# A change to a kernel

A Trainium2 kernel in Tile for eight cores. Each change is traced through the code before it is run; then its result is given, and at the end why.

## The inputs

From the reference program:

~~~python
D_MODEL = 1024
BATCH = 1
SEQ = 256
DEPTH = 1
EPS = 1e-6
ROPE_THETA = 10000.0
Q_BLOCK = 128
A_HEADS = 8
A_HEAD_DIM = 64
A_WIDTH = A_HEADS * A_HEAD_DIM
MOBA_BLOCK = 256
MOBA_TOPK = 3
B_HEADS = 8
B_NOPE = 64
B_ROPE = 32
B_QK = B_NOPE + B_ROPE
B_V = 64
B_Q_RANK = 384
B_KV_RANK = 256
B_WIDTH = B_HEADS * B_V
D_FF = 4 * D_MODEL
IN_SPLITS = (A_WIDTH, A_WIDTH, A_WIDTH, B_Q_RANK, B_KV_RANK, B_ROPE, D_MODEL, D_MODEL)
IN_WIDTH = sum(IN_SPLITS)
kernel_name = "hybrid_gated_moba_mla_block"
_drawn_inputs = setup_float32
def setup_float32(seed: int = 0) -> dict:
    key = jax.random.key(0)
    ks = jax.random.split(key, 15)
    def dense(k, fan_in, shape):
        return jax.random.normal(k, shape, jnp.float32) * fan_in ** -0.5
    def gain(k, shape):
        return 1.0 + 0.02 * jax.random.normal(k, shape, jnp.float32)
    return {
        "x": jax.random.normal(ks[0], (BATCH, SEQ, D_MODEL), jnp.float32),
        "g_mix": gain(ks[1], (DEPTH, D_MODEL)),
        "w_in": dense(ks[2], D_MODEL, (DEPTH, D_MODEL, IN_WIDTH)),
        "b_gate": 0.02 * jax.random.normal(ks[3], (DEPTH, 2, D_MODEL), jnp.float32),
        "g_cq": gain(ks[4], (DEPTH, B_Q_RANK)),
        "w_q_up": dense(ks[5], B_Q_RANK, (DEPTH, B_Q_RANK, B_HEADS * B_QK)),
        "g_ckv": gain(ks[6], (DEPTH, B_KV_RANK)),
        "w_kv_up": dense(ks[7], B_KV_RANK, (DEPTH, B_KV_RANK, B_HEADS * (B_NOPE + B_V))),
        "w_o_a": dense(ks[8], A_WIDTH, (DEPTH, A_WIDTH, D_MODEL)),
        "w_o_b": dense(ks[9], B_WIDTH, (DEPTH, B_WIDTH, D_MODEL)),
        "w_out": dense(ks[10], D_MODEL, (DEPTH, D_MODEL, D_MODEL)),
        "g_mlp": gain(ks[11], (DEPTH, D_MODEL)),
        "w_ff1": dense(ks[12], D_MODEL, (DEPTH, D_MODEL, D_FF)),
        "w_ff2": dense(ks[13], D_FF, (DEPTH, D_FF, D_MODEL)),
        "g_final": gain(ks[14], (D_MODEL,)),
    }
def setup_float32(seed=0):
    import zlib
    import numpy as np
    out = dict(_drawn_inputs(seed))
    spreads = {}
    factors = {'g_mix': 8.0, 'b_gate': 8.0, 'g_cq': 8.0, 'g_ckv': 8.0, 'g_mlp': 9.054, 'g_final': 8.278}
    for name, (base, spread) in spreads.items():
        noise = np.random.default_rng([zlib.crc32(name.encode()), seed]).standard_normal(out[name].shape)
        drawn = base * np.exp(spread * noise) if base else spread * noise
        out[name] = jnp.asarray(drawn.astype(out[name].dtype))
    for name, factor in factors.items():
        out[name] = (out[name] * factor).astype(out[name].dtype)
    return out
def setup_inputs():
    return {k: jnp.asarray(v).astype(jnp.bfloat16) for k, v in setup_float32(0).items()}
~~~

## The kernel

This version passes the check below. Lines that stand in the diff are not repeated here, as marked.

~~~python
import numpy as np
import ml_dtypes
import concourse.bass as bass
from concourse import mybir
AF = mybir.ActivationFunctionType
OP = mybir.AluOpType
X = mybir.AxisListType.X
BF = mybir.dt.bfloat16
F32 = mybir.dt.float32
H16 = mybir.dt.float16
EPS = 1e-6
ALL = ("core_a", "core_b", "hbm")
GROUPS = [list(range(8))]
def input_shard_spec():
    col = (None, None, ALL)
    return {
        "w_q_up": col,
        "w_kv_up": col,
        "w_o_a": col,
        "w_o_b": col,
        "w_out": col,
        "w_ff1": col,
        "w_ff2": (None, ALL, None),
    }
def _tables():
    pos = np.arange(256, dtype=np.float32)
    def cs(half):
        inv = np.power(np.float32(10000.0), -np.arange(half, dtype=np.float32) / np.float32(half))
        ang = pos[None, :] * inv[:, None].astype(np.float32)
        return np.cos(ang).astype(np.float32), np.sin(ang).astype(np.float32)
    c, s = cs(32)
    ta1 = np.concatenate([c * 0.125, c * 0.125, c, c], 0)
    ta2 = np.concatenate([s * 0.125, -s * 0.125, s, -s], 0)
    c, s = cs(16)
    tabb = np.concatenate([np.ones((64, 256), np.float32), c, c, -s, s], 0)
    p = np.arange(128)
    swap64 = (p[None, :] == (p[:, None] // 64) * 64 + (p[:, None] % 64 + 32) % 64).astype(np.float32)
    i, j = np.arange(32)[:, None], np.arange(64)[None, :] % 32
# ... lines 39 to 48 stand in the diff
    q = np.arange(16)
    fsel = np.zeros((16, 66), np.float32)
    fsel[:, 0:64] = (q % 2)[:, None]
    fsel[:, 64], fsel[:, 65] = 1 - q % 2, q % 2
    return cfa, cfb, krc, ssel, fsel
def kernel(tc, ins, outs):
    nc = tc.nc
    out = outs[0]
    cfa_d, cfb_d, krc_d, ssel_d, fsel_d = (nc.inline_tensor(t, name=f"const{i}") for i, t in enumerate(_tables()))
    w_in = ins["w_in"][0].rearrange("(k p) c -> p k c", p=128)
    V, S, G, P = nc.vector, nc.scalar, nc.gpsimd, nc.tensor
    SP = nc.sync
    TK = (slice(0, 128), slice(128, 256))
    def hold(inst, after):
        tc.add_manual_dep(inst.ins, after.ins.name, mybir.DependencyInfo(mybir.DependencyClass.Sync, mybir.DependencyReason.DATA), reason="load behind an exchange")
    with tc.manual_schedule(), tc.sbuf_pool(name="sb", bufs=1) as sb, tc.psum_pool(name="ps", bufs=1) as pp:
        def T(shape, dt, name):
            return sb.tile(shape, dt, name=name)
        def bank(i, name, shape=(128, 512), dt=F32):
            return pp.tile(list(shape), dt, name=name, tag=f"bank{i}")
        x2 = T([128, 2, 1024], BF, "x2")
        xin = ins["x"][0].rearrange("(t p) d -> p t d", p=128)
        SP.dma_start(out=x2[:, 0, :], in_=xin[:, 0, :])
        S.dma_start(out=x2[:, 1, :], in_=xin[:, 1, :])
        S.preload_act_table_set("natural_log_exp_and_others")
        grow = T([8, 128], BF, "grow")
        S.dma_start(out=grow[:], in_=ins["g_mix"][0].rearrange("(k p) -> k p", p=128))
        spid = SP.partition_id()
        gpid = G.partition_id()
        zer = T([128, 512], BF, "zer")
        V.memset(zer[:], 0.0)
        grow2 = T([32, 128], BF, "grow2")
        V.memset(grow2[:], 0.0)
        epsc = T([128, 1], F32, "epsc")
        V.memset(epsc[:], EPS)
        onesb = T([128, 128], BF, "onesb")
        V.memset(onesb[:], 1.0)
        ident = T([128, 128], BF, "ident")
        mask = T([128, 128], BF, "mask")
        G.affine_select(out=ident[:], in_=onesb[:], pattern=[[1, 128]], base=0, channel_multiplier=-1, compare_op=OP.is_equal, fill=0.0)
# ... lines 89 to 95 stand in the diff
            for _ in range(n):
                P.matmul(wps[:, 0:w], zer[:, 0:128], zer[:, 0:w], start=True, stop=True)
        G.dma_start(out=grow2[0:4, 0:80], in_=ins["g_cq"][0][0:320].rearrange("(k p) -> k p", p=80))
        G.dma_start(out=grow2[4:5, 0:64], in_=ins["g_cq"][:, 320:384])
        G.dma_start(out=grow2[4:5, 64:80], in_=ins["g_ckv"][:, 0:16])
# ... lines 101 to 108 stand in the diff
        G.dma_start(out=fsel[:], in_=fsel_d[:, :])
        wcs = T([128, 8, 128], BF, "wcs")
        V.memset(wcs[:, :, 80:96], 0.0)
        SP.dma_start(out=wcs[:, :, 0:80], in_=w_in[:, :, bass.ds(spid * 80 + 1536, 80)])
        SP.dma_start(out=wcs[:, :, 96:128], in_=w_in[:, :, 2176:2208])
        wqk = T([128, 8, 128], BF, "wqk")
        SP.dma_start(out=wqk[:, :, 0:64], in_=w_in[:, :, bass.ds(spid * 64, 64)])
        SP.dma_start(out=wqk[:, :, 64:128], in_=w_in[:, :, bass.ds(spid * 64 + 512, 64)])
        krc_t = T([128, 256], H16, "krc_t")
        SP.dma_start(out=krc_t[96:128, :], in_=krc_d[:, :])
        cfa = T([128, 1024], H16, "cfa")
        SP.dma_start(out=cfa[:], in_=cfa_d[:, :])
        ta1, ta2, tabb = (cfa[:, i * 256:(i + 1) * 256] for i in range(3))
        swap64, krm = cfa[:, 768:896], cfa[:, 896:1024]
        wv = T([128, 8, 64], BF, "wv")
        SP.dma_start(out=wv[:], in_=w_in[:, :, bass.ds(spid * 64 + 1024, 64)])
        wqu0 = T([128, 5, 96], BF, "wqu0")
        SP.dma_start(out=wqu0[0:80, 0:4, :], in_=ins["w_q_up"][0][0:320].rearrange("(s p) c -> p s c", p=80))
        SP.dma_start(out=wqu0[0:64, 4, :], in_=ins["w_q_up"][0][320:384])
        wkv0 = T([128, 4, 128], BF, "wkv0")
        SP.dma_start(out=wkv0[64:80, 0, :], in_=ins["w_kv_up"][0][0:16])
        SP.dma_start(out=wkv0[0:80, 1:4, :], in_=ins["w_kv_up"][0][16:256].rearrange("(s p) c -> p s c", p=80))
        ssx = T([128, 4], F32, "ssx")
        junk = T([128, 512], BF, "junk")
        junk2 = T([128, 512], BF, "junk2")
        vx = T([128, 2], F32, "vx")
        lnx = T([128, 2], F32, "lnx")
        rx = T([128, 2], F32, "rx")
        hn = T([128, 2, 1024], H16, "hn")
        gp = T([128, 8], F32, "gp")
        xT = T([128, 8, 256], H16, "xT")
        gps = bank(0, "gps", (128, 1024), BF)
        warm(8)
        P.transpose(gps[:, 0:8], grow[:], ident[0:8, 0:8])
        for t in range(2):
            S.activation(junk[:], x2[:, t, 0:512], AF.Square, accum_out=ssx[:, 2 * t:2 * t + 1])
            xv = x2[:, t, 512:1024]
            V.scalar_tensor_tensor(junk2[:], xv, 1.0, xv, OP.mult, OP.mult, accum_out=ssx[:, 2 * t + 1:2 * t + 2])
        V.tensor_copy(gp[:], gps[:, 0:8])
        V.tensor_tensor(vx[:], ssx[:, 0:4:2], ssx[:, 1:4:2], OP.add)
        S.activation(lnx[:], vx[:], AF.Ln, bias=epsc[:], scale=1.0 / 1024)
        S.activation(rx[:], lnx[:], AF.Exp, scale=-0.5)
        V.tensor_scalar_mul(hn[:, 0, :], x2[:, 0, :], rx[:, 0:1])
        S.activation(hn[:, 1, 512:1024], x2[:, 1, 512:1024], AF.Copy, scale=rx[:, 1:2])
        V.tensor_scalar_mul(hn[:, 1, 0:512], x2[:, 1, 0:512], rx[:, 1:2])
        for t in range(2):
            td = bank(1 + 2 * t, "xtd", (128, 8, 128), H16)
            ta = bank(2 + 2 * t, "xta", (128, 8, 128), H16)
            for k in range(5, 8):
                P.transpose(ta[:, k, :], hn[:, t, k * 128:(k + 1) * 128], idh[:])
            for k in range(5):
                P.transpose(td[:, k, :], hn[:, t, k * 128:(k + 1) * 128], idh[:])
            for k in range(5, 8):
                S.activation(xT[:, k, TK[t]], ta[:, k, :], AF.Copy, scale=gp[:, k:k + 1])
            V.tensor_tensor(xT[:, 0:5, TK[t]], td[:, 0:5, :], gp[:, 0:5].unsqueeze(2).to_broadcast([128, 5, 128]), OP.mult)
        csall = T([80, 8, 256], H16, "csall")
        stall = T([16, 256], F32, "stall")
# ... lines 166 to 174 stand in the diff
                return (i, n, dst, cc.last_trigger)
            def recv(h):
                cc.wait_inc(cc.sems[h[0]], h[1], acquire=[h[2]])
            cs = T([128, 256], H16, "cs")
            for t in range(2):
                csp = bank(5 + t, "csp")
                for k in (5, 6, 7, 0, 1, 2, 3, 4):
                    P.matmul(csp[:, 0:128], wcs[:, k, :], xT[:, k, TK[t]], start=(k == 5), stop=(k == 4))
                S.copy(cs[:, TK[t]], csp[:, 0:128])
            h_cs = send(0, csall[:], cs[0:80])
            gp2p = bank(4, "gp2p", (128, 1024), BF)
            P.transpose(gp2p[:, 0:32], grow2[:], ident[0:32, 0:32])
            gp2 = T([128, 32], F32, "gp2")
            S.copy(gp2[:], gp2p[:, 0:32])
            wqu = T([128, 5, 128], H16, "wqu")
            wkv = T([128, 4, 128], H16, "wkv")
            S.activation(wkv[64:80, 0, :], wkv0[64:80, 0, :], AF.Copy, scale=gp2[64:80, 4:5])
            for s in range(1, 4):
                S.activation(wkv[0:80, s, :], wkv0[0:80, s, :], AF.Copy, scale=gp2[0:80, 4 + s:5 + s])
            sqo = T([80, 256], BF, "sqo")
            V.tensor_tensor(sqo[:], cs[0:80], cs[0:80], OP.mult)
            krt = T([128, 2, 256], H16, "krt")
            V.tensor_tensor(krt[96:128, 0], cs[96:128], krc_t[96:128], OP.mult)
            V.tensor_tensor(krt[96:128, 1], cs[96:128], tabb[96:128], OP.mult)
            qkp = bank(0, "qkp")
            ssp = bank(1, "ssp")
            sst = T([2, 256], F32, "sst")
            for k in range(8):
                P.matmul(qkp[:, 0:256], wqk[:, k, :], xT[:, k, :], start=(k == 0), stop=(k == 7))
                if k == 3:
                    P.matmul(ssp[0:2, 0:256], ssel[:], sqo[:], start=True, stop=True)
            st_done = V.tensor_copy(sst[:], ssp[0:2, 0:256])
            h_st = send(11, stall[:], sst[:], repeat="R p f -> S (R p) f")
            wg = T([128, 2, 8, 128], BF, "wg")
            for i in range(2):
                d = SP.dma_start(out=wg[:, i], in_=w_in[:, :, bass.ds(spid * 128 + 2208 + 1024 * i, 128)])
                if i == 0:
                    hold(d, st_done)
            wo = T([128, 8, 128], BF, "wo")
            SP.dma_start(out=wo[0:64], in_=ins["w_o_a"][0].rearrange("(r p) c -> p r c", p=64))
            SP.dma_start(out=wo[64:128], in_=ins["w_o_b"][0].rearrange("(r p) c -> p r c", p=64))
            wout = T([128, 8, 128], BF, "wout")
            SP.dma_start(out=wout[:], in_=ins["w_out"][0].rearrange("(r p) c -> p r c", p=128))
            xo = T([128, 2, 128], BF, "xo")
# ... lines 219 to 225 stand in the diff
            V.memset(wqu[64:80, 4, :], 0.0)
            for s in range(5):
                h = 80 if s < 4 else 64
                V.tensor_scalar_mul(wqu[0:h, s, 0:96], wqu0[0:h, s, :], gp2[0:h, s:s + 1])
            kb = T([128, 256], H16, "kb")
            S.copy(kb[64:128, :], kr2[64:128, 0:256])
            va = T([128, 2, 64], H16, "va")
            qk1 = T([128, 256], H16, "qk1")
            qk2 = T([128, 256], H16, "qk2")
            V.tensor_tensor(qk1[:], qkp[:, 0:256], ta1, OP.mult)
# ... lines 236 to 241 stand in the diff
            for s in range(1, 4):
                P.matmul(knp[0:64, 0:256], wkv[0:80, s, 0:64], csall[0:80, 4 + s, :], start=False, stop=(s == 3))
            recv(h_st)
            kst = bank(5, "kst")
            P.matmul(kst[0:64, 0:256], fsel[:, 0:64], stall[:], start=True, stop=True)
            lk = T([128, 256], F32, "lk")
# ... lines 248 to 270 stand in the diff
                    self.q, self.k, self.v, self.lo, self.n, self.rq = q, k, v, lo, n, rq
                    self.nm = T([128, 4], F32, "nm" + n)
                    self.sm = T([128, 2], F32, "sm" + n)
                    self.rs = T([128, 2], F32, "rs" + n)
# ... lines 275 to 288 stand in the diff
                    for c, sp in ((1, self.s1[:, 0:256]), (0, self.s0[:, 0:128])):
                        V.tensor_reduce(out=nm[:, c:c + 1], in_=sp, op=OP.max, axis=X, negate=True)
                    if self.rq is not None:
                        V.tensor_tensor(nm[:, 2:4], nm[:, 0:2], self.rq[:, 0:2], OP.mult)
                def exps(self):
                    nm, rq = self.nm, self.rq
                    for c, sp, (a, b) in ((1, self.s1[:, 0:256], (128, 384)), (0, self.s0[:, 0:128], (0, 128))):
                        if rq is not None:
                            S.activation(self.pe[:, a:b], sp, AF.Exp, bias=nm[:, c + 2:c + 3], scale=rq[:, c:c + 1], accum_out=self.sm[:, c:c + 1])
                        else:
                            S.activation(self.pe[:, a:b], sp, AF.Exp, bias=nm[:, c:c + 1], accum_out=self.sm[:, c:c + 1])
                def sums(self, c):
                    V.reciprocal(self.rs[:, c:c + 1], self.sm[:, c:c + 1])
                    V.tensor_scalar_mul(self.dg[:, c, :], idh[:], self.rs[:, c:c + 1])
                def transposed(self, b1, b2):
                    t1, t2 = bank(b1, "t1" + self.n), bank(b2, "t2" + self.n)
# ... lines 305 to 311 stand in the diff
                    P.matmul(op[lo:lo + 64, 128:256], v[:, 1, :], pt[:, 256:384], start=True, stop=False)
                    P.matmul(op[lo:lo + 64, 128:256], v[:, 0, :], pt[:, 128:256], start=False, stop=True)
# ... lines 314 to 406 stand in the diff
            hold(d, z_done)
            for k in range(4):
                fold(k)
            warm(3)
            x1 = T([128, 256], BF, "x1")
            h_x = []
            for t in range(2):
                x1p = bank((5, 1)[t], "x1p")
                P.matmul(x1p[:, 0:128], xo[:, t, :], ident[:], start=True, stop=False)
                recv(h_z[t])
                for r in range(8):
                    P.matmul(x1p[:, 0:128], wout[:, r, :], zall[:, t, r, :], start=False, stop=(r == 7))
                x_done = S.copy(x1[:, TK[t]], x1p[:, 0:128])
                h_x.append(send(5 + t, x1all[:, t], x1[:, TK[t]]))
            w2 = T([128, 4, 1024], BF, "w2")
            w2v = ins["w_ff2"][0].rearrange("(f p) d -> p f d", p=128)
            d = SP.dma_start(out=w2[:, 0:2], in_=w2v[:, 0:2])
            hold(d, x_done)
# ... lines 425 to 431 stand in the diff
            ffb = ((0, 2), (3, 4))
            v1 = T([128, 2], F32, "v1")
            r1 = T([128, 2], F32, "r1")
            for t in range(2):
                recv(h_x[t])
                V.tensor_tensor(sq1[:, t], x1all[:, t], x1all[:, t], OP.mult)
                for hf in range(2):
                    up = bank(ffb[t][hf], "up")
                    for f in (2 * hf, 2 * hf + 1):
                        for k in range(8):
                            P.matmul(up[:, (f % 2) * 128:(f % 2) * 128 + 128], w1[:, k, f * 128:(f + 1) * 128], x1all[:, t, k, :], start=(k == 0), stop=(k == 7))
                    o = slice(2 * hf, 2 * hf + 2)
                    S.activation(ur[:, t, o, :].rearrange("p f n -> p (f n)"), up[:, 0:256], AF.Relu)
                    V.tensor_tensor(u2[:, t, o, :], ur[:, t, o, :], ur[:, t, o, :], OP.mult)
                s1p = bank(6, "s1p")
                for k in range(8):
# ... lines 448 to 507 stand in the diff
~~~

## The check

Each version is built for the chip and then run in the instruction-level simulator with its race detector on. The run must end, and the outputs must be finite and agree with the reference within bounds. A version can fail by a data race, a semaphore race, a deadlock, NaN or inf, wrong values, a read of memory that it has not written, or a refusal by the build. The simulator fills memory that was never written with NaN and refuses most reads of bytes that still belong to an earlier tile. Tile gives a tile its slot at its first write; tiles of one tag take their slots in the order in which the code first writes them, while other ready work may be reordered; a deadlock over slots is found when the kernel is built.

## Change 1, to the kernel above

~~~diff
--- before.py
+++ after.py
@@ -39,10 +39,10 @@
     krm = np.zeros((128, 128), np.float32)
     krm[96:, 0:64] = np.where(j == (i + 16) % 32, -1.0, 0.0)
     krm[96:, 64:128] = i == j
-    g = ((p[:, None] // 64 == p[None, :] // 64) & (p[:, None] // 4 == p[None, :] // 4)).astype(np.float32)
-    sel4 = (p[:, None] == p[None, :] % 4).astype(np.float32)
+    g = (p[:, None] // 8 == p[None, :] // 8).astype(np.float32)
+    sel8 = (p[:, None] == p[None, :] % 8).astype(np.float32)
     cfa = np.concatenate([ta1, ta2, tabb, swap64, krm], 1).astype(np.float16)
-    cfb = np.concatenate([sel4, g], 1).astype(np.float16)
+    cfb = np.concatenate([sel8, g], 1).astype(np.float16)
     krc = np.concatenate([c, c], 0).astype(np.float16)
     n = np.arange(640)
     ssel = np.stack([n < 384, n >= 384], 1).astype(np.float32).astype(ml_dtypes.bfloat16)
@@ -89,7 +89,7 @@
         G.affine_select(out=mask[:], in_=zer[:, 0:128], pattern=[[-1, 128]], base=0, channel_multiplier=1, compare_op=OP.is_ge, fill=-1e30)
         idh = T([128, 128], H16, "idh")
         V.tensor_copy(idh[:], ident[:])
-        z8 = T([128, 8, 128], BF, "z8")
+        z8 = T([128, 2, 8, 128], BF, "z8")
         V.memset(z8[:], 0.0)
         wps = bank(7, "wps")
         def warm(n, w=512):
@@ -101,8 +101,8 @@
         G.dma_start(out=grow2[5:8, 0:80], in_=ins["g_ckv"][0][16:256].rearrange("(k p) -> k p", p=80))
         G.dma_start(out=grow2[16:18, :], in_=ins["b_gate"][0][:, bass.ds(gpid * 128, 128)])
         G.dma_start(out=grow2[8:16, :], in_=ins["g_mlp"][0].rearrange("(k p) -> k p", p=128))
-        gf4 = T([4, 256], BF, "gf4")
-        G.dma_start(out=gf4[:], in_=ins["g_final"].rearrange("(j n) -> j n", j=4))
+        gf8 = T([8, 128], BF, "gf8")
+        G.dma_start(out=gf8[:], in_=ins["g_final"].rearrange("(j n) -> j n", j=8))
         ssel = T([80, 2], BF, "ssel")
         G.dma_start(out=ssel[:], in_=ssel_d[bass.ds(gpid * 80, 80), :])
         fsel = T([16, 66], F32, "fsel")
@@ -166,9 +166,9 @@
         oall = T([128, 8, 256], H16, "oall")
         zall = T([128, 2, 8, 128], H16, "zall")
         x1all = T([128, 2, 8, 128], BF, "x1all")
-        pall = T([128, 8, 256], BF, "pall")
-        outall = T([128, 8, 256], BF, "outall")
-        with tc.collective(replica_groups=GROUPS, shared_outs=[t[:] for t in (csall, stall, oall, zall, x1all, pall, outall)], sems=12) as cc:
+        pall = T([128, 2, 8, 128], BF, "pall")
+        outall = T([128, 2, 1024], BF, "outall")
+        with tc.collective(replica_groups=GROUPS, shared_outs=[t[:] for t in (csall, stall, oall, zall, x1all, pall, outall)], sems=14) as cc:
             def send(i, dst, src, **kw):
                 kw = kw or dict(repeat="R p f -> S p R f")
                 n = cc.remote_dma_broadcast_einops(dst, src, remote_sem=cc.sems[i], **kw)
@@ -219,7 +219,7 @@
             SP.dma_start(out=xo[:], in_=xin[:, :, bass.ds(spid * 128, 128)])
             cfb = T([128, 256], H16, "cfb")
             SP.dma_start(out=cfb[:], in_=cfb_d[:, :])
-            sel4, gones = cfb[:, 0:128], cfb[:, 128:256]
+            sel8, gones = cfb[:, 0:128], cfb[:, 128:256]
             kr2 = bank(2, "kr2")
             P.matmul(kr2[64:128, 0:256], krm[96:128, 64:128], krt[96:128, 0], start=True, stop=False)
             P.matmul(kr2[64:128, 0:256], krm[96:128, 0:64], krt[96:128, 1], start=False, stop=True)
@@ -236,6 +236,13 @@
             V.tensor_tensor(qk2[:], qkp[:, 0:256], ta2, OP.mult)
             V.tensor_copy(wqu[0:80, :, 96:112], wqu[0:80, :, 80:96])
             V.tensor_copy(wqu[0:80, :, 112:128], wqu[0:80, :, 64:80])
+            def masked(b1, b0, n):
+                s1, s0 = bank(b1, "s1" + n), bank(b0, "s0" + n)
+                P.matmul(s1[:, 128:256], ident[:], mask[:], start=True, stop=False)
+                P.matmul(s0[:, 0:128], ident[:], mask[:], start=True, stop=False)
+                return s1, s0
+            msk_b = masked(3, 6, "b")
+            warm(1)
             recv(h_cs)
             knp = bank(4, "knp")
             P.matmul(knp[0:64, 0:256], wkv[64:80, 0, 0:64], csall[64:80, 4, :], start=True, stop=False)
@@ -248,23 +255,29 @@
             rk = T([128, 256], F32, "rk")
             S.activation(lk[0:64], kst[0:64, 0:256], AF.Ln, bias=epsc[0:64], scale=1.0 / 256)
             S.activation(rk[0:64], lk[0:64], AF.Exp, scale=-0.5)
-            rot = bank(1, "rot")
-            P.matmul(rot[:, 0:256], idh[:], qk1[:], start=True, stop=False)
-            P.matmul(rot[:, 0:256], swap64, qk2[:], start=False, stop=True)
-            qa = T([128, 256], H16, "qa")
-            ka = T([128, 256], H16, "ka")
-            V.tensor_copy(ka[0:64], rot[64:128, 0:256])
-            S.copy(qa[0:64], rot[0:64, 0:256])
-            qbp = bank(2, "qbp")
+            qbp = bank(1, "qbp")
             for s in range(5):
                 h = 80 if s < 4 else 64
                 P.matmul(qbp[:, 0:256], wqu[0:h, s, :], csall[0:h, s, :], start=(s == 0), stop=(s == 4))
-            colp = bank(6, "colp")
+            rot = bank(2, "rot")
+            P.matmul(rot[:, 0:256], idh[:], qk1[:], start=True, stop=False)
+            P.matmul(rot[:, 0:256], swap64, qk2[:], start=False, stop=True)
+            msk_a = masked(0, 1, "a")
+            colp = bank(5, "colp")
             for t in range(2):
                 P.matmul(colp[:, t:t + 4:2], stall[:, TK[t]], fsel[:, 64:66], start=True, stop=True)
+            lc = T([128, 4], F32, "lc")
+            rc = T([128, 4], F32, "rc")
+            qa = T([128, 256], H16, "qa")
+            ka = T([128, 256], H16, "ka")
             qb = T([128, 256], H16, "qb")
             V.scalar_tensor_tensor(qb[:], qbp[:, 0:256], float(96 ** -0.5), tabb, OP.mult, OP.mult)
             V.tensor_tensor(kb[0:64, :], knp[0:64, 0:256], rk[0:64, :], OP.mult)
+            S.activation(lc[:, 0:2], colp[:, 0:2], AF.Ln, bias=epsc[:], scale=1.0 / 384)
+            S.activation(lc[:, 2:4], colp[:, 2:4], AF.Ln, bias=epsc[:], scale=1.0 / 256)
+            S.activation(rc[:], lc[:], AF.Exp, scale=-0.5)
+            S.copy(qa[0:64], rot[0:64, 0:256])
+            V.tensor_copy(ka[0:64], rot[64:128, 0:256])
             oab = T([128, 256], H16, "oab")
             class Attn:
                 def __init__(self, q, k, v, lo, n, rq=None):
@@ -275,14 +288,11 @@
                     self.pe = T([128, 384], H16, "pe" + n)
                     self.dg = T([128, 2, 128], H16, "dg" + n)
                     self.pt = T([128, 384], H16, "pt" + n)
-                def scores(self, b1, b0):
+                def scores(self, s1, s0):
                     q, k = self.q, self.k
-                    s1 = self.s1 = bank(b1, "s1" + self.n)
-                    s0 = self.s0 = bank(b0, "s0" + self.n)
+                    self.s1, self.s0 = s1, s0
+                    P.matmul(s1[:, 128:256], q[:, 128:256], k[:, 128:256], start=False, stop=True)
                     P.matmul(s1[:, 0:128], q[:, 128:256], k[:, 0:128], start=True, stop=True)
-                    P.matmul(s1[:, 128:256], ident[:], mask[:], start=True, stop=False)
-                    P.matmul(s1[:, 128:256], q[:, 128:256], k[:, 128:256], start=False, stop=True)
-                    P.matmul(s0[:, 0:128], ident[:], mask[:], start=True, stop=False)
                     P.matmul(s0[:, 0:128], q[:, 0:128], k[:, 0:128], start=False, stop=True)
                 def maxima(self):
                     nm = self.nm
@@ -305,7 +315,7 @@
                     for b in (1, 2, 0):
                         tp = t2 if b == 2 else t1
                         P.matmul(tp[:, b * 128:(b + 1) * 128], self.pe[:, b * 128:(b + 1) * 128], self.dg[:, 1 if b else 0, :], start=True, stop=True)
-                    S.copy(self.pt[:, 256:384], t2[:, 256:384])
+                    V.tensor_copy(self.pt[:, 256:384], t2[:, 256:384])
                     V.tensor_copy(self.pt[:, 0:256], t1[:, 0:256])
                 def values(self, bk):
                     op, lo, v, pt = bank(bk, "op" + self.n), self.lo, self.v, self.pt
@@ -314,93 +324,86 @@
                     P.matmul(op[lo:lo + 64, 0:128], v[:, 0, :], pt[:, 0:128], start=True, stop=True)
                     return S.copy(oab[lo:lo + 64, :], op[lo:lo + 64, 0:256])
             at = Attn(qa[0:64], ka[0:64], va, 0, "a")
-            at.scores(0, 3)
+            bt = Attn(qb, kb, None, 64, "b", rq=rc)
+            bt.scores(*msk_b)
+            at.scores(*msk_a)
+            bt.maxima()
+            bt.exps()
             at.maxima()
-            lc = T([128, 4], F32, "lc")
-            rc = T([128, 4], F32, "rc")
-            S.activation(lc[:, 0:2], colp[:, 0:2], AF.Ln, bias=epsc[:], scale=1.0 / 384)
-            S.activation(lc[:, 2:4], colp[:, 2:4], AF.Ln, bias=epsc[:], scale=1.0 / 256)
-            S.activation(rc[:], lc[:], AF.Exp, scale=-0.5)
             at.exps()
-            bt = Attn(qb, kb, None, 64, "b", rq=rc)
-            warm(1)
-            bt.scores(4, 5)
-            vp = bank(2, "vp")
-            for t in range(2):
-                for k in range(8):
-                    P.matmul(vp[:, t * 64:(t + 1) * 64], xT[:, k, TK[t]], wv[:, k, :], start=(k == 0), stop=(k == 7))
-            vbp = bank(6, "vbp")
+            vbp = bank(4, "vbp")
             for t in range(2):
                 o = vbp[:, t * 64:(t + 1) * 64]
                 P.matmul(o, csall[64:80, 4, TK[t]], wkv[64:80, 0, 64:128], start=True, stop=False)
                 for s in range(1, 4):
                     P.matmul(o, csall[0:80, 4 + s, TK[t]], wkv[0:80, s, 64:128], start=False, stop=(s == 3))
-            bt.maxima()
-            V.reciprocal(at.rs[:], at.sm[:])
-            V.tensor_scalar_mul(at.dg[:, 1, :], idh[:], at.rs[:, 1:2])
-            V.tensor_scalar_mul(at.dg[:, 0, :], idh[:], at.rs[:, 0:1])
-            bt.exps()
-            S.copy(va[:].rearrange("p t c -> p (t c)"), vp[:, 0:128])
+            vp = bank(2, "vp")
+            for t in range(2):
+                for k in range(8):
+                    P.matmul(vp[:, t * 64:(t + 1) * 64], xT[:, k, TK[t]], wv[:, k, :], start=(k == 0), stop=(k == 7))
             vb = T([128, 2, 64], H16, "vb")
             for t in range(2):
                 S.activation(vb[:, t, :], vbp[:, t * 64:(t + 1) * 64], AF.Copy, scale=rc[:, 2 + t:3 + t])
             bt.v = vb
-            g0 = bank(1, "g0")
+            g0 = bank(5, "g0")
             def gate0(ks):
                 for k in ks:
                     P.matmul(g0[:, 0:256], wg[:, 0, k, :], xT[:, k, :], start=(k == 0), stop=(k == 7))
             gate0(range(4))
-            at.transposed(0, 3)
             bt.sums(1)
-            gate0(range(4, 6))
+            bt.sums(0)
+            bt.transposed(3, 6)
+            gate0(range(4, 8))
+            at.sums(1)
+            at.sums(0)
+            ob_done = bt.values(4)
+            h_ob = send(2, oall[64:128], oab[64:128])
+            at.transposed(0, 1)
+            S.copy(va[:].rearrange("p t c -> p (t c)"), vp[:, 0:128])
+            nbg = T([128, 2], F32, "nbg")
+            V.tensor_scalar_mul(nbg[:], gp2[:, 16:18], -1.0)
+            gates = [[T([128, 256], F32, f"ge{i}"), T([128, 256], F32, f"gg{i}")] for i in range(2)]
+            def gate_exp(i, g):
+                S.activation(gates[i][0][:], g[:, 0:256], AF.Exp, bias=nbg[:, i:i + 1], scale=-1.0)
+            def gate_rest(i):
+                S.activation(gates[i][0][:], gates[i][0][:], AF.Ln, bias=1.0)
+                S.activation(gates[i][1][:], gates[i][0][:], AF.Exp, scale=-1.0)
+            gate_exp(0, g0)
             oa_done = at.values(2)
             h_oa = send(1, oall[0:64], oab[0:64])
-            bt.sums(0)
-            gate0(range(6, 8))
-            bt.transposed(4, 5)
-            warm(1, 256)
-            ob_done = bt.values(6)
-            h_ob = send(2, oall[64:128], oab[64:128])
             w1r = T([128, 8, 512], BF, "w1r")
             w1v = ins["w_ff1"][0].rearrange("(k p) f -> p k f", p=128)
             d = SP.dma_start(out=w1r[:, 0:4], in_=w1v[:, 0:4])
-            hold(d, ob_done)
+            hold(d, oa_done)
             SP.dma_start(out=w1r[:, 4:6], in_=w1v[:, 4:6])
-            g1 = bank(0, "g1")
+            g1 = bank(3, "g1")
             for k in range(8):
                 P.matmul(g1[:, 0:256], wg[:, 1, k, :], xT[:, k, :], start=(k == 0), stop=(k == 7))
-            nbg = T([128, 2], F32, "nbg")
-            V.tensor_scalar_mul(nbg[:], gp2[:, 16:18], -1.0)
-            gate = []
-            for i, g in enumerate((g0, g1)):
-                ge = T([128, 256], F32, f"ge{i}")
-                S.activation(ge[:], g[:, 0:256], AF.Exp, bias=nbg[:, i:i + 1], scale=-1.0)
-                S.activation(ge[:], ge[:], AF.Ln, bias=1.0)
-                gg = T([128, 256], F32, f"gg{i}")
-                S.activation(gg[:], ge[:], AF.Exp, scale=-1.0)
-                gate.append(gg)
-            recv(h_oa)
-            ya = bank(3, "ya")
+            gate_exp(1, g1)
+            gate_rest(1)
+            gate_rest(0)
+            recv(h_ob)
+            yb = bank(6, "yb")
             for r in range(8):
-                P.matmul(ya[:, 0:256], wo[0:64, r, :], oall[0:64, r, :], start=(r == 0), stop=(r == 7))
-            za = T([128, 256], F32, "za")
-            V.tensor_tensor(za[:], ya[:, 0:256], gate[0][:], OP.mult)
-            gfin = T([128, 256], F32, "gfin")
-            gfp = bank(6, "gfp")
-            P.matmul(gfp[:, 0:256], sel4[0:4, :], gf4[:], start=True, stop=True)
-            S.copy(gfin[:], gfp[:, 0:256])
+                P.matmul(yb[:, 0:256], wo[64:128, r, :], oall[64:128, r, :], start=(r == 0), stop=(r == 7))
+            zb = T([128, 256], F32, "zb")
+            V.tensor_tensor(zb[:], yb[:, 0:256], gates[1][1][:], OP.mult)
+            gfin = T([128, 128], F32, "gfin")
+            gfp = bank(0, "gfp")
+            P.matmul(gfp[:, 0:128], sel8[0:8, :], gf8[:], start=True, stop=True)
+            S.copy(gfin[:], gfp[:, 0:128])
             w1 = T([128, 8, 512], BF, "w1")
             def fold(k):
                 V.tensor_scalar_mul(w1[:, k, :], w1r[:, k, :], gp2[:, 8 + k:9 + k])
-            recv(h_ob)
-            zb = T([128, 256], F32, "zb")
+            recv(h_oa)
+            za = T([128, 256], F32, "za")
             z = T([128, 256], H16, "z")
             h_z = []
             for t in range(2):
-                yb = bank((2, 4)[t], "yb")
+                ya = bank((2, 4)[t], "ya")
                 for r in range(8):
-                    P.matmul(yb[:, 0:128], wo[64:128, r, :], oall[64:128, r, TK[t]], start=(r == 0), stop=(r == 7))
-                V.tensor_tensor(zb[:, TK[t]], yb[:, 0:128], gate[1][:, TK[t]], OP.mult)
+                    P.matmul(ya[:, 0:128], wo[0:64, r, :], oall[0:64, r, TK[t]], start=(r == 0), stop=(r == 7))
+                V.tensor_tensor(za[:, TK[t]], ya[:, 0:128], gates[0][1][:, TK[t]], OP.mult)
                 z_done = V.tensor_tensor(z[:, TK[t]], zb[:, TK[t]], za[:, TK[t]], OP.add)
                 h_z.append(send(3 + t, zall[:, t], z[:, TK[t]]))
             d = SP.dma_start(out=w1r[:, 6:8], in_=w1v[:, 6:8])
@@ -425,7 +428,7 @@
             SP.dma_start(out=w2[:, 2:4], in_=w2v[:, 2:4])
             for k in range(4, 8):
                 fold(k)
-            warm(4)
+            warm(1)
             u2 = T([128, 2, 4, 128], BF, "u2")
             ur = T([128, 2, 4, 128], BF, "ur")
             sq1 = T([128, 2, 8, 128], BF, "sq1")
@@ -448,60 +451,52 @@
                     P.matmul(s1p[:, t:t + 1], sq1[:, t, k, :], onesb[:, 0:1], start=(k == 0), stop=(k == 7))
                 V.tensor_scalar(v1[:, t:t + 1], s1p[:, t:t + 1], 1.0 / 1024, EPS, OP.mult, OP.add)
                 V.reciprocal(r1[:, t:t + 1], v1[:, t:t + 1])
-                for j in range(4):
-                    m0 = t * 64 + j
-                    G.tensor_copy(z8[:, 2 * j:2 * j + 2, m0:t * 64 + 64:4], x1all[:, t, 2 * j:2 * j + 2, bass.ds(gpid * 16, 16)])
+                for c in range(8):
+                    G.tensor_copy(z8[:, t, c, c:128:8], x1all[:, t, c, bass.ds(gpid * 16, 16)])
             part = T([128, 2, 1024], BF, "part")
             h_p = []
-            for t in range(2):
-                for h in range(2):
-                    fp = bank((5, 1, 0, 2)[2 * t + h], "fp")
-                    for f in range(4):
-                        P.matmul(fp[:], u2[:, t, f, :], w2[:, f, h * 512:(h + 1) * 512], start=(f == 0), stop=(f == 3))
-                    dst = part[:, t, h * 512:(h + 1) * 512]
-                    if h == 0:
-                        S.activation(dst, fp[:], AF.Copy, scale=r1[:, t:t + 1])
-                    else:
-                        V.tensor_scalar_mul(dst, fp[:], r1[:, t:t + 1])
-                h_p.append(send(7 + t, pall[t * 64:(t + 1) * 64], part[:, t, :].rearrange("p (j n) -> p j n", j=4), rearrange="R (S a) j n -> S (a j) R n"))
-            ssf = T([128, 1], F32, "ssf")
-            lf = T([128, 1], F32, "lf")
-            rf = T([128, 1], F32, "rf")
-            res = T([128, 256], BF, "res")
-            fsq = T([128, 256], F32, "fsq")
             gonef = T([128, 128], F32, "gonef")
             S.copy(gonef[:], gones)
+            for t in range(2):
+                for h in range(2):
+                    last = t == 1 and h == 1
+                    w = 256 if last else 512
+                    for c in range(512 // w):
+                        fp = bank((5, 1, 0, 2, 6)[2 * t + h + c], "fp")
+                        cols = slice(h * 512 + c * w, h * 512 + (c + 1) * w)
+                        for f in range(4):
+                            P.matmul(fp[:, 0:w], u2[:, t, f, :], w2[:, f, cols], start=(f == 0), stop=(f == 3))
+                        if h == 0 or (last and c == 0):
+                            S.activation(part[:, t, cols], fp[:, 0:w], AF.Copy, scale=r1[:, t:t + 1])
+                        else:
+                            V.tensor_scalar_mul(part[:, t, cols], fp[:, 0:w], r1[:, t:t + 1])
+                    h_p.append(send(7 + 2 * t + h, pall[:, t].rearrange("(a h j) r n -> a h j r n", h=2, j=4)[:, h], part[:, t, h * 512:(h + 1) * 512].rearrange("p (j n) -> p j n", j=4), rearrange="R (S a) j n -> S a j R n"))
+            ssf = T([128, 2], F32, "ssf")
+            lf = T([128, 2], F32, "lf")
+            rf = T([128, 2], F32, "rf")
+            res = T([128, 2, 128], BF, "res")
+            fsq = T([128, 2, 128], F32, "fsq")
             fins = []
             for t in range(2):
-                o = slice(t * 64, (t + 1) * 64)
                 fin = bank(3 + t, "fin")
                 fins.append(fin)
-                for par in range(2):
-                    for j in range(4):
-                        P.matmul(fin[o, par * 128:(par + 1) * 128], z8[:, 2 * j + par, o], ident[:], start=(j + par == 0), stop=False)
-            tots = [bank(5, "tot0"), bank(6, "tot1")]
+                for c in range(8):
+                    P.matmul(fin[:, 0:128], z8[:, t, c, :], ident[:], start=(c == 0), stop=False)
+            tots = [bank(5, "tot0"), bank(1, "tot1")]
             def last_norm(t):
-                o = slice(t * 64, (t + 1) * 64)
-                S.activation(lf[o], tots[t][o, 0:1], AF.Ln, bias=epsc[o], scale=1.0 / 1024)
-                S.activation(rf[o], lf[o], AF.Exp, scale=-0.5)
-                V.scalar_tensor_tensor(res[o], fins[t][o, 0:256], rf[o], gfin[o], OP.mult, OP.mult)
-                return send(9 + t, outall[o], res[o])
+                S.activation(lf[:, t:t + 1], tots[t][:, 0:1], AF.Ln, bias=epsc[:], scale=1.0 / 1024)
+                S.activation(rf[:, t:t + 1], lf[:, t:t + 1], AF.Exp, scale=-0.5)
+                V.scalar_tensor_tensor(res[:, t], fins[t][:, 0:128], rf[:, t:t + 1], gfin[:], OP.mult, OP.mult)
+                return send((12, 13)[t], outall[:, t], res[:, t], repeat="R (a j) n -> S (R a) (j n)", sizes={"j": 8})
             h_r = []
             for t in range(2):
-                o = slice(t * 64, (t + 1) * 64)
-                recv(h_p[t])
+                recv(h_p[2 * t])
+                recv(h_p[2 * t + 1])
                 for r in range(8):
-                    P.matmul(fins[t][o, 0:256], ident[o, o], pall[o, r, :], start=False, stop=(r == 7))
-                    if t == 1 and r == 3:
-                        P.matmul(tots[0][0:64, 0:1], gonef[0:64, 0:64], ssf[0:64], start=True, stop=True)
-                        h_r.append(last_norm(0))
-                S.activation(fsq[o], fins[t][o, 0:256], AF.Square, accum_out=ssf[o])
-                if t == 0:
-                    warm(1)
-            P.matmul(tots[1][64:128, 0:1], gonef[64:128, 64:128], ssf[64:128], start=True, stop=True)
-            h_r.append(last_norm(1))
+                    P.matmul(fins[t][:, 0:128], ident[:], pall[:, t, r, :], start=False, stop=(r == 7))
+                S.activation(fsq[:, t], fins[t][:, 0:128], AF.Square, accum_out=ssf[:, t:t + 1])
+                P.matmul(tots[t][:, 0:1], gonef[:], ssf[:, t:t + 1], start=True, stop=True)
+                h_r.append(last_norm(t))
             for t in range(2):
                 recv(h_r[t])
-                SP.dma_start(
-                    out=out[0, t * 128:(t + 1) * 128, :].rearrange("(S a) (j n) -> (a j) S n", S=8, j=4),
-                    in_=outall[t * 64:(t + 1) * 64])
+                SP.dma_start(out=out[0, t * 128:(t + 1) * 128, :], in_=outall[:, t])
~~~

### Trace

1. Hunks in order.
   - Tables: `g` groups eight rows and `sel8` replaces `sel4`; both stay 128x128 in `cfb`.
   - `z8` becomes [128,2,8,128]; `gf4` [4,256] becomes `gf8` [8,128].
   - `pall` is [128,2,8,128], `outall` [128,2,1024], `sems=14`.
   - `masked` opens mask groups early: banks 3 and 6 for b, 0 and 1 for a.
   - `qbp` moves to bank 1, `rot` to 2, `colp` to 5; the `lc`/`rc` work moves up.
   - `scores` takes ready tiles and swaps its first two matmuls; a `pt` copy moves to Vector.
   - Branch b goes before a; the gates are split; `yb` is whole on bank 6, `ya` halved on banks 2 and 4.
   - Warm-ups change.
   - The tail uses 128-row tiles, four partial sends (semaphores 7 to 10) and final sends on 12 and 13; the store is plain.

2. Tables. `sel8[p, m] = (p == m % 8)`, so `gfp` row m is row m % 8 of `gf8`, which is `g_final[(m % 8)*128 : +128]`. Both operands have 8 rows, and `gfin` is [128,128]. `gones` sums each run of eight partitions. With row 8a+c meaning token a, column block c, a run is one token's 1024 columns, matching `scale=1.0 / 1024`. Consistent.

3. Does `z8` fill correctly? For each c, `c:128:8` names c, c+8, ..., c+120: 16 places for c=0, 3 and 7 alike. The source is 16 tokens at `gpid * 16`. The memset writes all 2x8x128 elements first. `matmul(fin, z8[:, t, c, :], ident)` gives `fin[m, n] = z8[n, t, c, m]`, nonzero only at m=8a+c. Eight accumulations place every residual block. GpSimd touches SBUF only. `z8` grows by 2048 bytes and `gfin` shrinks by 512; no space question follows.

4. Banks up to the scores. Bank 3 held `xtd` of t=1 and bank 6 `csp` of t=1, both read before `masked(3, 6, "b")`. Bank 4 for `knp` follows the `gp2` copy; bank 5 for `kst` follows the `cs` copy. `qbp` on bank 1 follows `st_done`. `rot` on bank 2 follows the `kb` copy of `kr2`. `colp` on bank 5 follows the `lk` read of `kst`.

5. `masked(0, 1, "a")` writes bank 1 while `qbp` still lives there: the reader `V.scalar_tensor_tensor(qb[:], qbp[:, 0:256], ...)` stands later in the text. Is that a slot deadlock? TensorE stops at the `s0a` mask matmul until `qb` is written. `qb` needs the five `qbp` matmuls, issued earlier on TensorE, and `tabb`. Earlier Vector work (`qk1`, `qk2`, the `wqu` copies) needs only earlier TensorE results. Nothing before `qb` on Vector waits for `colp` or a score. `s0a` waits for a read that can proceed, so no cycle closes. Bank 0 is clear once `qk1` and `qk2` have read `qkp`.

6. Do the early mask groups survive? The Trainium skill's PSUM page says a first matmul clears the written bits of its whole bank on the quadrants written, leaving data. In `scores`, `s1[:, 128:256]` is finished with `start=False, stop=True` before `s1[:, 0:128]` uses `start=True`. The old order would have cleared the open group's bits; the new order does not. `s0` has one group. `warm(1)` goes to bank 7. The masked sum is kept.

7. Scores and softmax. `rc` is written before `bt.maxima()` multiplies by it. Vector runs `qb`, `kb`, `ka`, b maxima, a maxima; ScalarE runs `rc`, `qa`, b exps, a exps. Each waits only on earlier work. `vbp` takes bank 4 after `kb` read `knp`; `vp` takes bank 2 after `qa` and `ka` read `rot`; `g0` takes bank 5 after `lc` read `colp`.

8. Transposes and values. b uses banks 3 and 6 after its scores were read; `bt.v = vb` precedes `bt.values(4)`, and bank 4 is free after the `vb` copies. The changed copy reads PSUM and writes SBUF float16, legal on Vector. a uses banks 0 and 1; `va` is copied before `at.values(2)`, which reuses `vp`'s bank after that copy. All three `pt` blocks are written in both branches.

9. Gates and projections. `g1` takes bank 3 after Vector reads `t1b`. `gate_exp(0, g0)` follows `gate0(range(4, 8))` in the text, so g0 is complete. `gate_rest` fills `gates[i][1]`, read as `gates[1][1]` by `zb` and `gates[0][1]` by `za`. `yb` on bank 6 follows the `t2b` copy, and its reads of `oall[64:128]` follow `recv(h_ob)`. `ya` reads `oall[0:64]` after `recv(h_oa)`. The sums give the same `z`.

10. Later banks. `gfp` on 0 is read before `up`; `x1p` on 5 and 1 follows `gate_exp(0)` and `t2a`. `up` on 2, 3, 4 follows `ya`, `g1`, `ya`. `s1p` on 6 follows `zb`. The index `2 * t + h + c` gives 5, 1, 0, then 2 and 6 for the split last half; bank 6 is free after `v1`. The columns are 0:512, 512:1024, 0:512, 512:768, 768:1024, so `part` is covered once. `fin` on 3 and 4 follows the ReLU reads; `tots` on 5 and 1 follows the `part` copies.

11. Semaphores. Sends use 0, 11, 1 to 6, 7+2t+h = 7, 8, 9, 10, then 12 and 13: fourteen distinct indices under `sems=14`. Both halves are received before `pall[:, t]` is read. No count is shared.

12. Partial exchange. The destination `(a h j) r n` with h fixed is [16,4,8,128] at partition 8a+4h+j. The source, `(S a) j n`, has eight destinations, 16 tokens and four blocks. Token a's column h*512+j*128+n lands on row 8a+(4h+j), matching `z8` and `gfin`; h=0 and h=1 fill all 128 rows.

13. That destination steps partitions in two dimensions. The skill's DMA page warns that a plain SBUF pattern stepping partitions beyond dim 0 mis-addresses. Does it apply? The old call wrote `(a j)` partitions from a source holding `a` on partitions and `j` in the free dimension, so the helper already had to spread j over partitions. The new step of 8 differs, since a and j no longer merge. How the helper lowers it is not printed. The two halves interleave without sharing a byte, but a bounding-range tracker could see overlap. This risk stays open without a printed fault.

14. Final exchange. `res[:, t]` is [128,128], read as `(a j) n` with j=8; it lands at partition R*16+a, columns j*128+n. Senders cover 128 tokens by 1024 columns, and the store `out[0, t * 128:(t + 1) * 128, :]` matches row for row. `sizes` passes through `**kw`; the helper's signature is not printed.

15. Last norm. `ssf`, `lf`, `rf` have one column per t, written before use. `tots[t]` has one matmul with K=128. `fins[t]` closes at r=7 before the Square. TensorE waits on ScalarE for `ssf` of t=0 before the second tile's sums, and that Square needs only earlier work.

16. No printed line gives a failure. The riskiest new access is the interleaved `pall` destination, whose index map closes with `[:, h]` and both `recv` calls, leaving only the helper's lowering unknown. Next is the bank 1 handover, closed by `qb` needing nothing from later TensorE work. The forecast is a pass.

Verdict before the run: it passes the check (chance of passing: 77 in 100).

### Result

The version was refused by the build.

~~~text
AssertionError: an SBUF operand that walks partition rows in a dim other than its first is built with AP.rearrange_multi_partition, not passed as a plain AP: AP(tensor=Tile(name='pall_225', shape=VecI64([128, 2, 8, 128]), dtype=dt.bfloat16, base_partition=0, manual_sbuf_range=None, manual_base_name=None, donated_from=None), offset=0, ap=[[16384, 16], [2048, 4], [128, 8], [1, 128]], const_val=None, runtime_checks=(), dep_tracking_offset=None)
~~~

## Trying a fix

Step 13 named this operand. In the message, `[16384, 16]` steps eight partition rows of 2048 elements and `[2048, 4]` one, so a half's 64 rows cannot merge. Ordering rows as (h, a, j) makes them contiguous; `g`, `sel8`, `z8` and the final sends must use that order.

~~~diff
--- before.py
+++ after.py
@@ -40,6 +40,6 @@
     krm[96:, 0:64] = np.where(j == (i + 16) % 32, -1.0, 0.0)
     krm[96:, 64:128] = i == j
-    g = (p[:, None] // 8 == p[None, :] // 8).astype(np.float32)
-    sel8 = (p[:, None] == p[None, :] % 8).astype(np.float32)
+    g = (p[:, None] % 64 // 4 == p[None, :] % 64 // 4).astype(np.float32)
+    sel8 = (p[:, None] == p[None, :] // 64 * 4 + p[None, :] % 4).astype(np.float32)
     cfa = np.concatenate([ta1, ta2, tabb, swap64, krm], 1).astype(np.float16)
     cfb = np.concatenate([sel8, g], 1).astype(np.float16)
@@ -169,5 +169,5 @@
         pall = T([128, 2, 8, 128], BF, "pall")
         outall = T([128, 2, 1024], BF, "outall")
-        with tc.collective(replica_groups=GROUPS, shared_outs=[t[:] for t in (csall, stall, oall, zall, x1all, pall, outall)], sems=14) as cc:
+        with tc.collective(replica_groups=GROUPS, shared_outs=[t[:] for t in (csall, stall, oall, zall, x1all, pall, outall)], sems=16) as cc:
             def send(i, dst, src, **kw):
                 kw = kw or dict(repeat="R p f -> S p R f")
@@ -453,5 +453,5 @@
                 V.reciprocal(r1[:, t:t + 1], v1[:, t:t + 1])
                 for c in range(8):
-                    G.tensor_copy(z8[:, t, c, c:128:8], x1all[:, t, c, bass.ds(gpid * 16, 16)])
+                    G.tensor_copy(z8[:, t, c, c // 4 * 64 + c % 4:c // 4 * 64 + 64:4], x1all[:, t, c, bass.ds(gpid * 16, 16)])
             part = T([128, 2, 1024], BF, "part")
             h_p = []
@@ -471,5 +471,5 @@
                         else:
                             V.tensor_scalar_mul(part[:, t, cols], fp[:, 0:w], r1[:, t:t + 1])
-                    h_p.append(send(7 + 2 * t + h, pall[:, t].rearrange("(a h j) r n -> a h j r n", h=2, j=4)[:, h], part[:, t, h * 512:(h + 1) * 512].rearrange("p (j n) -> p j n", j=4), rearrange="R (S a) j n -> S a j R n"))
+                    h_p.append(send(7 + 2 * t + h, pall[h * 64:(h + 1) * 64, t], part[:, t, h * 512:(h + 1) * 512].rearrange("p (j n) -> p j n", j=4), rearrange="R (S a) j n -> S (a j) R n"))
             ssf = T([128, 2], F32, "ssf")
             lf = T([128, 2], F32, "lf")
@@ -488,5 +488,5 @@
                 S.activation(rf[:, t:t + 1], lf[:, t:t + 1], AF.Exp, scale=-0.5)
                 V.scalar_tensor_tensor(res[:, t], fins[t][:, 0:128], rf[:, t:t + 1], gfin[:], OP.mult, OP.mult)
-                return send((12, 13)[t], outall[:, t], res[:, t], repeat="R (a j) n -> S (R a) (j n)", sizes={"j": 8})
+                return [send(12 + 2 * t + h, outall[:, t, h * 512:(h + 1) * 512], res[h * 64:(h + 1) * 64, t], repeat="R (a j) n -> S (R a) (j n)", sizes={"j": 4}) for h in range(2)]
             h_r = []
             for t in range(2):
@@ -499,4 +499,5 @@
                 h_r.append(last_norm(t))
             for t in range(2):
-                recv(h_r[t])
+                for h in h_r[t]:
+                    recv(h)
                 SP.dma_start(out=out[0, t * 128:(t + 1) * 128, :], in_=outall[:, t])
~~~

Each half now lands on `pall[h * 64:(h + 1) * 64, t]` with the `(a j)` form that the version before the change used. Row 64h+4a+j holds token a, block 4h+j, in the residual, the gain and the sum of squares alike. The final send becomes two per tile, on semaphores 12 to 15, and both are received before the plain store. The open risks are the helper's handling of `(a j)` on the source, hidden so far, and the larger semaphore count. Chance of passing: 71 in 100.

The patched version passed the check.

The run confirms that the build accepts the contiguous 64-row destinations and that the row order (h, a, j) gives right values; the patched version was not run on a chip. The patch cures the fault and keeps the four partial sends and the plain store. It gives up the single final send per tile: there are now four, with `sems=16`. Whether `sizes={"j": 8}` on a whole tile would have passed is not shown. No printed line needs the same mend.

## Why change 1 failed

The message gives the rule: an SBUF operand that walks partition rows in a dim other than its first may not be passed as a plain AP. The skill's SBUF and DMA pages agree that partitions come from dim 0 alone. Before the change the destination was the plain slice `pall[t * 64:(t + 1) * 64]`, whose rows follow each other, and the split into `a` and `j` stood only in the string `S (a j) R n`.

On a chip. The build refuses this version, so no program exists and nothing reaches a chip.

The trace in hindsight. Step 13 reached the deciding line and let it go. It named the dim-0 rule, argued that "the helper already had to spread j over partitions", and noted that "a and j no longer merge". It then left the risk open "without a printed fault", although the split destination that breaks the rule is itself printed.

The old call handed over an unsplit slice; the new one handed in an operand already split, with `S a j R n`. Comparing the partition dims of the two destinations, one against two, would have shown the breach.

Step 12's row arithmetic is right but tests values, not whether the operand is legal. Step 16 then said "No printed line gives a failure", which is false: the line of the partial send gives it. It said that the index map "closes with `[:, h]`", the very slice that prevents the merge, and forecast a pass. The patched version orders the rows so that each half is one run, and the slice needs no second partition dim.

To carry over. When a change passes a rearranged or sliced SBUF view as an operand, write out its [step, count] list with the dims that can merge merged: if a dim other than the first still steps whole partition rows, the plain AP breaks the partition rule, even where its index map is correct. The message names `AP.rearrange_multi_partition` as the way to build such an operand; another way is to order the rows so that one dim walks them.
